# A change to a kernel

A Trainium2 kernel in Tile. Each change is traced through the code before it is run; then its result is given, and at the end why.

## The inputs

From the reference program:

~~~python
D_MODEL = 1024
BATCH = 1
SEQ = 2048
DEPTH = 1
DEC_BATCH = 8
DEC_SEQ = 4
PAST_LEN = 4096
PAGE_SIZE = 128
D_MIX = D_MODEL
N_HEADS_ATT = 8
HEAD_DIM = 64
D_ATT = N_HEADS_ATT * HEAD_DIM
N_GROUPS_SGU = 8
SGU_GROUP_DIM = 64
D_SGU = N_GROUPS_SGU * SGU_GROUP_DIM
CHUNK = 128
BRANCHES = ((128, 1), (512, 4), (2048, 16))
WINDOW = max(w for w, _ in BRANCHES)
Q_BLOCK = 128
N_BUCKETS = 32
MAX_DISTANCE = WINDOW
D_FF = -(-8 * D_MODEL // (3 * 256)) * 256
D_IN = 3 * D_ATT + 2 * D_SGU
EPS = 1e-6
NEG_INF = -1e30
kernel_name = "hymba_dilated_sgu_decoder_step"
_drawn_inputs = setup_inputs
def setup_inputs(seed: int = 0) -> dict:
    key = jax.random.key(seed)
    ks = jax.random.split(key, 20)
    wb = min(WINDOW, PAST_LEN)
    f32 = jnp.float32
    nrm = lambda k, shape: jax.random.normal(k, shape, dtype=f32)
    return {
        "x_prompt": nrm(ks[0], (BATCH, SEQ, D_MODEL)),
        "x_sample": nrm(ks[1], (DEC_BATCH, DEC_SEQ, D_MODEL)),
        "cache_k_win": nrm(ks[2], (DEPTH, DEC_BATCH, wb, N_HEADS_ATT, HEAD_DIM)),
        "cache_v_win": nrm(ks[3], (DEPTH, DEC_BATCH, wb, N_HEADS_ATT, HEAD_DIM)),
        "norm1_g": 1.0 + 0.02 * nrm(ks[4], (DEPTH, D_MODEL)),
        "w_in": nrm(ks[5], (DEPTH, D_MODEL, D_IN)) * D_MODEL ** -0.5,
        "sgu_ln_g": 1.0 + 0.02 * nrm(ks[6], (DEPTH, D_SGU)),
        "sgu_ln_b": 0.02 * nrm(ks[7], (DEPTH, D_SGU)),
        "sgu_w": nrm(ks[8], (DEPTH, N_GROUPS_SGU, CHUNK, CHUNK)) * CHUNK ** -0.5,
        "sgu_b": 1.0 + 0.02 * nrm(ks[9], (DEPTH, N_GROUPS_SGU, CHUNK)),
        "w_out": nrm(ks[10], (DEPTH, D_MIX, D_MODEL)) * D_MIX ** -0.5,
        "norm2_g": 1.0 + 0.02 * nrm(ks[11], (DEPTH, D_MODEL)),
        "w_gate": nrm(ks[12], (DEPTH, D_MODEL, D_FF)) * D_MODEL ** -0.5,
        "w_up": nrm(ks[13], (DEPTH, D_MODEL, D_FF)) * D_MODEL ** -0.5,
        "w_down": nrm(ks[14], (DEPTH, D_FF, D_MODEL)) * D_FF ** -0.5,
        "rel_bias": 0.5 * nrm(ks[15], (N_BUCKETS, N_HEADS_ATT)),
        "final_g": 1.0 + 0.02 * nrm(ks[16], (D_MODEL,)),
    }
def setup_inputs(seed=0):
    import zlib
    import numpy as np
    out = dict(_drawn_inputs(seed))
    spreads = {}
    factors = {'norm1_g': 2.871,
     'sgu_ln_g': 2.743,
     'sgu_ln_b': 2.849,
     'sgu_b': 4.716,
     'norm2_g': 4.571,
     'final_g': 2.854}
    for name, (base, spread) in spreads.items():
        noise = np.random.default_rng([zlib.crc32(name.encode()), seed]).standard_normal(out[name].shape)
        drawn = base * np.exp(spread * noise) if base else spread * noise
        out[name] = jnp.asarray(drawn.astype(out[name].dtype))
    for name, factor in factors.items():
        out[name] = (out[name] * factor).astype(out[name].dtype)
    return out
~~~

## The kernel

This version passes the check below. Parts that the changes do not touch are left out, as marked.

~~~python
import math
from contextlib import ExitStack
import numpy as np
import concourse.bass as bass
import concourse.tile as tile
from concourse import mybir
from concourse._compat import with_exitstack
from concourse.masks import make_identity
F32 = mybir.dt.float32
F32R = mybir.dt.float32r
AF = mybir.ActivationFunctionType
OP = mybir.AluOpType
# ... lines 13 to 16 left out
P = 128
T = 2048
NT = T // P
D = 1024
KD = D // P
H = 8
C = 64
DA = 512
FF = 2816
NF = FF // P
SB = 8
ST = 4
SR = SB * ST
# ... lines 30 to 33 left out
def dap(t, offset, pattern):
    return bass.AP(tensor=t.tensor, offset=t.offset + offset, ap=pattern)
# ... lines 36 to 40 left out
    def at(self, step, phase, fn, *args):
        self.events.append((step, self.PHASES.index(phase), self.n, fn, args))
        self.n += 1
# ... lines 44 to 49 left out
def hymba_step(ctx: ExitStack, tc: tile.TileContext, A: dict, O: dict):
# ... lines 51 to 54 left out
    dram = ctx.enter_context(tc.tile_pool(name="dram", bufs=1, space=DRAM))
# ... lines 56 to 67 left out
    v_d = dram.tile([T, H, 2, C], F32, name="v_d")
# ... lines 69 to 85 left out
    def small(tag, width, bufs, rows=P):
# ... lines 87 to 108 left out
    at = plan.at
# ... lines 110 to 142 left out
        half, ki, k = n // (5 * KD), n // KD % 5, n % KD
# ... lines 144 to 150 left out
        act.activation(wh, r, AF.Copy, scale=g1c[:, k:k + 1])
# ... lines 152 to 160 left out
        act.activation(x, x, AF.Square, accum_out=ss[:, t:t + 1])
# ... lines 162 to 190 left out
    xs = consts.tile([P, KD, 2 * SR], F32R, name="xs", tag="cats").rearrange("p k (a b) -> p k a b", a=2)
# ... lines 192 to 200 left out
    def sample_split():
        act.activation(mask["xn"], mask["xn"], AF.Square, accum_out=sss)
        rstd_of(rstds[:, 0:1], sss, D, 2 * SR, 1)
        dve.tensor_scalar(rstds[:, 1:2], rstds[:, 0:1], 0.125, None, op0=OP.mult)
        act.activation(xs[:, :, 0, :], mask["xr"], AF.Copy)
# ... lines 206 to 208 left out
    def products(half, ki, gi, k):
# ... lines 210 to 216 left out
        wh, wl = W[(half * 5 + ki) * KD + k]
        for j, t in enumerate(GROUPS[gi]):
# ... lines 219 to 221 left out
            pe.matmul(o[j], xl[:, k, :], wh, start=False, stop=(k == KD - 1))
        if len(GROUPS[gi]) == 2 and half == 0:
            for z, w_ in enumerate((wh, wl)):
                pe.matmul(o[2][0:2 * SR, :], xs[:, k].rearrange("p a b -> p (a b)"), w_, start=(k == 0 and z == 0),
                          stop=(k == KD - 1 and z == 1))
    zn = {}
    def scaled(key, ps, t):
        zn[key, t] = z = zn_tile()
        act.activation(z, ps, AF.Copy, scale=(rstdn if key == "q" else rstd)[:, t:t + 1])
    def transposed(which, key, t):
# ... lines 232 to 236 left out
        act.activation(thl[:, 0], pt, AF.Copy)
# ... lines 238 to 248 left out
    def store_values(t):
        sync.dma_start(v_d[t * P:(t + 1) * P], zn.pop(("vv", t)).bitcast(F32))
    def layer_norm_a(src, rows):
        st = small("bn", 6, 2, rows)
        mv = small("mv", 2, 3, rows)
        dve.bn_stats(st, src)
        dve.bn_aggr(mv, st)
        v = small("ln_v", 1, 3, rows)
        r = small("ln_r", 1, 3, rows)
        dve.tensor_scalar(v, mv[:, 1:2], EPS, None, op0=OP.add)
        act.activation(r, v, AF.Sqrt)
        return mv, v, r
    def layer_norm_b(src, rows, mv, v, r):
        newton(r, v)
        dve.scalar_tensor_tensor(src, src, mv[:, 0:1], lng[:rows], op0=OP.subtract, op1=OP.mult)
        act.activation(src, src, AF.Copy, scale=r)
        pool.tensor_add(src, src, lnb[:rows])
# ... lines 266 to 274 left out
    def scaled_u(ps, t):
        if t % 4 == 0:
            un[t // 4] = quad_tile()
        act.activation(un[t // 4][:, t % 4], ps, AF.Copy, scale=rstd[:, t:t + 1])
    def gates(g, g2):
        pt = ps_t(0)
        vh, vl = vn[g]
        for e in range(2):
            gg = g2 * 2 + e
            pg = pt[:, e * 256:(e + 1) * 256].rearrange("p (n c) -> p n c", n=4)
            for i, (w_, v_) in enumerate(((wg_h, vh), (wg_h, vl), (wg_l, vh))):
                pe.matmul(pg, w_[:, gg, :], v_[:, :, gg * C:(gg + 1) * C], start=(i == 0), stop=(i == 2))
        for e in range(2):
            gg = g2 * 2 + e
            u = un[g].rearrange("p n (g c) -> p n g c", g=H)[:, :, gg, :]
            dve.scalar_tensor_tensor(u, pt[:, e * 256:(e + 1) * 256].rearrange("p (n c) -> p n c", n=4),
                                     sgb[:, gg:gg + 1], u, op0=OP.add, op1=OP.mult)
    def gated(g, ct):
# ... lines 293 to 296 left out
        act.activation(so, pt, AF.Copy)
    def store_gated(g, ct):
        sync.dma_start(cat_d[DA + ct * P:DA + (ct + 1) * P, g * 512:(g + 1) * 512], zn.pop(("so", g, ct)))
    def sample_rows(kind, ps):
        sc = rstds[:, 1:2] if kind == "q" else rstds[:, 0:1]
        if kind in "ug":
            p = pair_tile(F32)
            t_, z = p[0:SR, 0], p[0:SR, 1]
        else:
            t_, z = zn_tile()[0:SR], zn_tile()[0:SR]
        act.activation(t_, ps[SR:2 * SR, :], AF.Copy, scale=sc[SR:2 * SR])
        dve.scalar_tensor_tensor(z, ps[0:SR, :], sc[0:SR], t_, op0=OP.mult, op1=OP.add)
# ... lines 309 to 311 left out
    def sample_store(kind):
        z = zn["s", kind]
        sync.dma_start(zs_d["qkv".index(kind)], z)
        if kind != "q":
            sync.dma_start(dap(O[kind + "s"], (WB - ST) * DA, [[WB * DA, SB], [DA, ST], [1, DA]]), z)
# ... lines 317 to 320 left out
    def sample_gate():
# ... lines 322 to 324 left out
        for gg in range(H):
            cs = slice(gg * C, (gg + 1) * C)
            pe.matmul(pg[0:SR, cs], wbd[:, gg, :], z[:, cs], start=True, stop=True)
        for gg in range(H):
            cs = slice(gg * C, (gg + 1) * C)
            dve.scalar_tensor_tensor(vns[:, cs], pg[0:SR, cs], sgbs[:, gg:gg + 1], vns[:, cs], op0=OP.add, op1=OP.mult)
        sync.dma_start(cs_d[:, DA:D], vns)
# ... lines 332 to 340 left out
    def table(c0, n, dst):
# ... lines 342 to 344 left out
        act.activation(l_, pt[0:H, 0:n], AF.Copy, scale=-1.0)
        sync.dma_start(dst, l_)
    def table_spread():
        sync.dma_start(b12_d, dap(l12_d, 127, [[768, H], [-1, P], [1, 640]]))
        sync.dma_start(b3_d, dap(l3_d, 127, [[256, H], [-1, P], [1, P]]))
# ... lines 350 to 363 left out
    hm = sp.tile([2 * SR, H, C], F32, name="hm")
    sel = sp.tile([2 * SR, ST], F32, name="sel")
    unit = {}
    def unit_load(key, src, zi, u, b, t):
# ... lines 368 to 372 left out
        if u == 0:
            n = NFAR + ST
            sync.dma_start(x[0:NFAR], dap(src, base + t * DA, [[16 * DA, NFAR], [1, DA]]))
            act.dma_start(x[NFAR:n], dap(src, base + 1920 * DA, [[DA, ST], [1, DA]]))
        elif u == 1:
            n = NMID
            sync.dma_start(x[0:n], dap(src, base + (1536 + t) * DA, [[4 * DA, n], [1, DA]]))
        else:
            n = P
            sync.dma_start(x[0:P - ST], dap(src, base + 1924 * DA, [[DA, P - ST], [1, DA]]))
            sync.dma_start(x[P - ST:P], zs_d[zi, b * ST:(b + 1) * ST, :])
        unit[key] = (x, n)
    def query_load(b, t):
        unit["q", b, t] = q = sp.tile([P, DA], F32, name="qb", tag="qv", bufs=2)
        act.dma_start(q, dap(zs_d, (b * ST + t) * DA, [[0, P], [1, DA]]))
# ... lines 388 to 403 left out
    def softmax_a(bg):
# ... lines 405 to 407 left out
        nm = small("nm", 3, 2)
        pp = S[:, :, bg * 4:bg * 4 + 4, :].rearrange("p u b t -> p u (b t)")
        dve.tensor_reduce(nm[:, 0:1], pt[:, 0:3 * P], axis=AX.X, op=OP.max)
        dve.tensor_scalar(nm[:, 1:2], nm[:, 0:1], -1.0, None, op0=OP.mult)
        act.activation(pp, pt[:, 0:3 * P].rearrange("p (u t) -> p u t", u=3), AF.Exp, bias=nm[:, 1:2], accum_out=nm[:, 2:3])
        unit["p", bg] = (pp, nm)
    def softmax_b(bg):
        pp, nm = unit["p", bg]
        dve.reciprocal(nm[:, 2:3], nm[:, 2:3])
        dve.tensor_scalar(pp, pp, nm[:, 2:3], None, op0=OP.mult)
    def softmax_c(bg):
# ... lines 419 to 423 left out
        act.activation(pT.rearrange("p u b t h -> p (u b t h)"), pt[:, 0:3 * P], AF.Copy)
    def probabilities(b):
        pT = unit["pT", b // 4]
        bi = b % 4
        for u in range(2):
            hi = bass.AP(tensor=z0.tensor, offset=z0.offset + u * ST * 2 * SR, ap=[list(z0.ap[0]), [2 * SR + H, ST], [1, H]])
            lo = bass.AP(tensor=z0.tensor, offset=z0.offset + u * ST * 2 * SR + SR, ap=[list(z0.ap[0]), [2 * SR + H, ST], [1, H]])
            dve.tensor_copy(hi, pT[:, u, bi])
            dve.tensor_sub(lo, pT[:, u, bi], hi.bitcast(F32))
    def near_probabilities(b):
        pT = unit["pT", b // 4]
        bi = b % 4
        unit["z1"] = z1 = sp.tile([P, 2, ST * H], F32R, name="z1", tag="z1", bufs=1)
        src = pT[:, 2, bi].rearrange("p t h -> p (t h)")
# ... lines 438 to 456 left out
    def sample_out_b():
# ... lines 458 to 460 left out
        act.activation(ao, pa[0:ST, :], AF.Copy)
# ... lines 462 to 473 left out
    for n in range(3, 2 * 5 * KD):
        need = n // KD * 24 + n % KD
# ... lines 476 to 484 left out
    n1 = [(0, 2), (1, 3), (3, 5), (5, 7), (7, 9), (9, 11), (11, 13), (13, 15)] + [(17 + 2 * i, 19 + 2 * i) for i in range(8)]
    for t, (a, b) in enumerate(n1):
        at(a, "misc", norm1_load, t)
        at(b, "out", norm1_square, t)
    for s0, a, b in ((6, 0, 3), (12, 3, 6), (16, 6, 8), (36, 8, 16)):
        at(s0, "early", norm1_scale, a, b)
# ... lines 491 to 503 left out
    for half in range(2):
        for ki, kind in enumerate(ORDER[half]):
            for gi, tiles in enumerate(GROUPS):
                start = ((half * 5 + ki) * 3 + gi) * 8
                for k in range(KD):
                    at(start + k, "values", products, half, ki, gi, k)
                e0 = start + 8
                last = e0 == 240
                key = (half, ki, gi)
                for j, tj in enumerate(tiles):
                    t = half * 8 + tj
                    e = e0 + (0 if last else 2 * j)
                    ps = lambda key=key, j=j: outs[key][j]
                    if kind == "u":
                        at(e, "out", lambda ps=ps, t=t: scaled_u(ps(), t))
                        continue
                    at(e, "early" if last else "out", lambda ps=ps, t=t, kind=kind: scaled(kind, ps(), t))
# ... lines 521 to 526 left out
                    elif kind == "v":
# ... lines 528 to 542 left out
                if half == 0 and gi == 2:
# ... lines 544 to 546 left out
                    elif kind == "g":
# ... lines 548 to 553 left out
    for i, (b, t, u) in enumerate(key_units):
# ... lines 555 to 563 left out
    at(151, "early", sample_bias)
    V0 = 160
    for bg in range(2):
        s0 = V0 - 8 + bg * 36
        at(s0, "turn", softmax_a, bg)
        at(s0 + 2, "early", softmax_b, bg)
        at(s0 + 3, "turn", softmax_c, bg)
    for b in range(SB):
        s0 = V0 + 19 * b // 2
        at(s0 - 3, "misc", near_probabilities, b)
        at(s0, "early", probabilities, b)
        for i, (u, t) in enumerate([(2, 0)] + [(u, t) for u in range(2) for t in range(ST)]):
            at(s0 + i - 3, "misc", unit_load, ("v", b, i), A["cache_v"], 2, u, b, t)
            at(s0 + i - 1, "out", value_unit_split, b, i, u, t)
            at(s0 + i, "out", value_unit, b, i, u, t)
        at(s0 + 9, "early", sample_out_a)
        at(s0 + 9, "out", sample_out_b)
        at(s0 + 10, "store", sample_out_c, b)
    plan.run(190)
    gate_stack.close()
    hev_stack = ExitStack()
    hev = hev_stack.enter_context(tc.tile_pool(name="hev", bufs=1, side="right", reuse_waits="tile"))
    B0 = 240
# ... lines 587 to 592 stand in the diff
        qk = hev if h % 2 == 0 else hod
        for nm, w_, parts in (("qh", 0, (0, 0)), ("k", 1, (0, 1)), ("ql", 0, (1, 1))):
            t_ = d[nm] = qk.tile([P, T], F32R, name=nm, tag="qk", bufs=3)
            for s in range(2):
                sync.dma_start(t_[s * C:(s + 1) * C, :].bitcast(F32), qk_d[w_, parts[s], rows, :])
                yield
        b3 = d["b3"] = hev.tile([P, P], F32, name="b3", tag="b3", bufs=2)
        sync.dma_start(b3, b3_d[h])
# ... lines 601 to 609 stand in the diff
        k0 = max(0, n - 4)
        nk = n + 1 - k0
        w = nk * P
        s = ps_s().rearrange("p a b -> p (a b)")
        n1 = 3 if nk == 5 else nk
        c0 = 512 - n1 * P
        segs = [(c0, 512, k0 * P)]
        if nk > n1:
            segs.append((512, 512 + (nk - n1) * P, (k0 + n1) * P))
        qs = slice(n * P, (n + 1) * P)
        for z, q in ((0, "qh"), (1, "ql")):
            for a, b_, t0 in segs:
                pe.matmul(s[:, a:b_], d[q][:, qs], d["k"][:, t0:t0 + b_ - a], start=(z == 0), stop=(z == 1))
        e = ap_.tile([P, 640], F32, name="e", tag="e", bufs=3)
        dve.tensor_tensor_reduce(e[:, 0:w], s[:, c0:c0 + w], d["b12"][:, 640 - w:640], 1.0, BIG,
                                 OP.add, OP.min, st[:, 0, n:n + 1])
        it.update(e=e, k0=k0, nk=nk, w=w)
    def band_exp(it):
        e, st, n, w = it["e"], it["st"], it["n"], it["w"]
        act.activation(e[:, 0:w], e[:, 0:w], AF.Exp, bias=st[:, 0, n:n + 1], scale=-1.0,
                       accum_out=st[:, 1, n:n + 1])
    def band_turn(it):
# ... lines 632 to 638 left out
        for a in range(0, nk, 3):
# ... lines 640 to 647 left out
            act.activation(hh, p3, AF.Copy)
# ... lines 649 to 652 left out
    def band_values(it, part):
        grp, d, G = it["grp"], it["d"], it["n"] // 4
        if part == 0:
# ... lines 656 to 658 left out
        L = len(order)
        for x in range(part * L // 3, (part + 1) * L // 3):
            i = order[x]
            j0, j1 = max(0, i - 4), min(3, i)
            for z, pp in ((0, "ph"), (1, "pl")):
                pe.matmul(o[:, j0 * P:(j1 + 1) * P].rearrange("p (a b) -> p a b", b=P), d["vb"][:, 4 * G - 4 + i, :],
                          grp[pp][:, 16 - 4 * i + 5 * j0:16 - 4 * i + 5 * j1 + 1:5, :],
                          start=(x == 0 and z == 0), stop=(x == L - 1 and z == 1))
    def band_out(it):
        ob = ap_.tile([P, 512], F32, name="ob", tag="ob", bufs=2)
        act.activation(ob, it["grp"]["o"], AF.Copy)
        it["ob"] = ob
    def band_store(it):
        G, h, ob = it["n"] // 4, it["h"], it["ob"]
        sync.dma_start(dap(o_d, h * C * T + G * 512, [[DA * T, 2], [T, C], [1, 512]]), ob)
    def strided_scores(it):
# ... lines 675 to 677 left out
        for a in range(4):
            qs = bass.ds(r4 * 4 + a, P, step=NT)
            pe.matmul(s[:, a * P:(a + 1) * P], d["qh"][:, qs], d["k"][:, qs], start=True, stop=False)
            pe.matmul(s[:, a * P:(a + 1) * P], d["ql"][:, qs], d["k"][:, qs], start=False, stop=True)
        for a in range(4):
            r = r4 * 4 + a
            dve.tensor_tensor_reduce(e[:, a, :], s[:, a * P:(a + 1) * P], d["b3"], 1.0, BIG,
                                     OP.add, OP.min, st[:, 2, r:r + 1])
        it["e"] = e
    def strided_exp(it):
        e, st, r4 = it["e"], it["st"], it["n"]
        for a in range(4):
            r = r4 * 4 + a
            act.activation(e[:, a, :], e[:, a, :], AF.Exp, bias=st[:, 2, r:r + 1], scale=-1.0,
                           accum_out=st[:, 3, r:r + 1])
    def strided_turn(it):
# ... lines 694 to 698 left out
        act.activation(eh, pt, AF.Copy)
        it.update(eh=eh, el=el, lo=[(el, pt, eh)])
    def strided_values(it):
        d, r4 = it["d"], it["n"]
        it["o"] = o = ps_o()
        for a in range(4):
            sl = slice(a * P, (a + 1) * P)
            pe.matmul(o[:, sl], d["vp"][:, r4 * 4 + a, :], it["eh"][:, sl], start=True, stop=False)
            pe.matmul(o[:, sl], d["vp"][:, r4 * 4 + a, :], it["el"][:, sl], start=False, stop=True)
    def strided_out(it):
        r4, grp = it["n"], it["grp"]
        if r4 == 0:
            grp["o3"] = ap_.tile([P, P, NT], F32, name="o3", tag="o3", bufs=1)
        rs = slice(r4 * 4, r4 * 4 + 4)
        act.activation(grp["o3"][:, :, rs].rearrange("p i r -> p r i"),
                       it["o"].rearrange("p (r i) -> p r i", r=4), AF.Copy)
    def strided_store(it):
        h, grp = it["h"], it["grp"]
        sync.dma_start(dap(o_d, (2 * DA + h * C) * T, [[DA * T, 2], [T, C], [1, T]]),
# ... lines 718 to 725 left out
    def stats_store(h, st):
        sync.dma_start(dap(st_d, h * 2 * T, [[P, 32], [1, P]]), st["sc"])
    def stats_load(h):
        s12[h] = hsmall("s12", 2 * NT, 2).rearrange("p (a t) -> p a t", a=2)
        sync.dma_start(s12[h], dap(st_d, h * 2 * T, [[NT, P], [T, 2], [1, NT]]))
    def weights_a(h, st):
        f = hsmall("f", 3 * NT, 2).rearrange("p (a t) -> p a t", a=3)
        dve.tensor_tensor(f[:, 2, :], s12[h][:, 0, :], st["t"][:, 2, :], op=OP.min)
# ... lines 734 to 737 left out
    def weights_b(h, st, f):
        m = f[:, 2, :]
        dd = hsmall("dd", 2 * NT, 2).rearrange("p (a t) -> p a t", a=2)
# ... lines 741 to 744 left out
        dve.tensor_mul(f[:, 0:2, :], f[:, 0:2, :], m.unsqueeze(1).broadcast_to([P, 2, NT]))
    def weights_store(h, f):
        sync.dma_start(dap(f_d, h * 2 * T, [[NT, P], [T, 2], [1, NT]]), f[:, 0:2, :])
    MC = 256
    def merge_tiles():
        return (ap_.tile([P, 4, MC], F32, name="mx", tag="mx", bufs=2), ap_.tile([P, 2, MC], F32, name="mf", tag="mf", bufs=2))
    def merge_load(mg, h, t0, tiles):
        x, ff = mg[t0] = tiles()
        w, row = x.shape[-1], h * C
        sync.dma_start(x, dap(o_d, row * T + t0, [[T, P], [DA * T, 4], [1, w]]))
        for e in range(2):
            sync.dma_start(ff[e * C:(e + 1) * C], dap(f_d, (h + e) * 2 * T + t0, [[0, C], [T, 2], [1, w]]))
    def merge(mg, t0, eng):
        x, ff = mg[t0]
# ... lines 759 to 763 left out
    def merge_store(mg, h, t0):
        x = mg.pop(t0)[0][:, 0, :]
        sync.dma_start(cat_d[h * C:h * C + P, t0:t0 + x.shape[-1]], x)
# ... lines 767 to 774 left out
    def sgu_load(u):
        tt = u % NT
        sgu["r", u] = r = raw_tile()
        sync.dma_start(r.rearrange("p (k t) -> p k t", k=4), cat_d[DA:D, tt * P:(tt + 1) * P].rearrange("(k p) t -> p k t", p=P))
    def sgu_split(u, eng):
# ... lines 780 to 784 left out
    def sgu_load_x(u):
        half, tt = u // NT, u % NT
        sgu["x", u] = x = zn_tile()
        sync.dma_start(x, A["x_prompt"][tt * P:(tt + 1) * P, half * 512:(half + 1) * 512])
    def sgu_part(u, k):
# ... lines 790 to 796 left out
    def sgu_out(u):
        x = sgu["x", u]
        dve.tensor_add(x, x, sgu.pop(u)["o"])
    def sgu_store(u):
        half, tt = u // NT, u % NT
        sync.dma_start(x1_d[tt * P:(tt + 1) * P, half * 512:(half + 1) * 512], sgu.pop(("x", u)))
    cats = consts.tile([P, KD, 2 * SR], F32R, name="cats", tag="cats")
# ... lines 804 to 806 left out
    def sgu_sample_cat():
# ... lines 808 to 812 left out
        pt3 = pt[:, 0:KD * SR].rearrange("p (k t) -> p k t", k=KD)
        act.activation(cats[:, :, 0:SR], pt3, AF.Copy)
# ... lines 815 to 824 left out
    def sgu_sample_out():
        x, ps = sgu["sx"], sgu["sp"]
        tmp = zn_tile()[0:SR]
        act.activation(tmp, ps[SR:2 * SR], AF.Copy)
# ... lines 829 to 832 left out
    def begin(h):
        loads[h] = load_head(h)
        sts[h] = dict(t=hsmall("st", 4 * NT, 3).rearrange("p (a t) -> p a t", a=4))
    def load(h):
        next(loads[h])
    def scores(it):
        it.update(d=heads[it["h"]], st=sts[it["h"]]["t"])
        (strided_scores if it["kind"] == "s" else band_scores)(it)
    items = []
    for h in range(H):
        grp, grp_s = {}, {}
        part_s = [dict(kind="s", h=h, n=r4, grp=grp_s) for r4 in range(4)]
        part_b = []
        for n in range(NT):
            if n % 4 == 0:
                grp = {}
            part_b.append(dict(kind="b", h=h, n=n, grp=grp))
        items += part_s + part_b if h else part_b[0:4] + part_s + part_b[4:]
    L = B0 + len(items) - 1
# ... lines 852 to 859 stand in the diff
        if it["kind"] == "s":
            at(x + 1, "exp", strided_exp, it)
            at(x + 3, "turn", strided_turn, it)
            at(x + 4, "low", low_parts, it)
            at(x + 4, "values", strided_values, it)
            at(x + 5, "out", strided_out, it)
            if n == 3:
                at(x + 6, "out", strided_store, it)
            continue
        at(x + 1, "exp", band_exp, it)
        at(x + 2, "turn", band_turn, it)
        at(x + 3, "low", low_parts, it)
        if n % 4 == 3:
            for part in range(3):
                at(x + 3 + part, "values", band_values, it, part)
            at(x + 6, "early" if n == NT - 1 or (h == 0 and n == 3) else "mid", band_out, it)
            at(x + 7, "early", band_store, it)
        if n == 2 and h < H - 1:
            at(x, "misc", begin, h + 1)
            for y in range(9):
                at(x + y, "misc", load, h + 1)
        if n == NT - 1:
            end = h == H - 1
            y = x + 3 if end else x + 4
            at(x + 3, "scores" if end else "misc", lambda h=h: stats(sts[h]))
            at(y, "misc", lambda h=h: stats_store(h, sts[h]))
            at(y + 2, "misc", stats_load, h)
            y = x + 7 if end else x + 10
# ... lines 888 to 890 left out
            if h % 2 == 1 and not end:
                mg = {}
                for ch in range(T // MC):
                    at(x + 14 + 4 * ch, "misc", merge_load, mg, h - 1, ch * MC, merge_tiles)
                    at(x + 17 + 4 * ch, "misc", merge, mg, ch * MC, pool)
                    at(x + 20 + 4 * ch, "misc", merge_store, mg, h - 1, ch * MC)
# ... lines 897 to 899 left out
    at(B0 + 19, "misc", sgu_sample_cat_load)
    at(B0 + 22, "scores", sgu_sample_cat)
    at(B0 + 22, "misc", sgu_sample_load, 0)
    at(B0 + 24, "scores", sgu_sample)
    at(B0 + 25, "scores", sgu_sample_out)
    at(B0 + 27, "misc", sgu_sample_store, 0)
    spots = [B0 + i for i, it in enumerate(items) if it["kind"] == "b" and it["n"] in (3, 7, 11)]
    del spots[NT + 1], spots[0]
    for u in range(2 * NT):
        if u == NT:
            for k in range(4):
                at(x0 + 8 + k, "misc", sgu_weight, 1, k)
                at(x0 + 10 + k, "out", sgu_weight_split, k)
            x1 = [B0 + i for i, it in enumerate(items) if it["n"] == NT - 1][5]
            at(x1 + 6, "misc", sgu_sample_load, 1)
# ... lines 915 to 934 stand in the diff
    hv = left.enter_context(tc.tile_pool(name="hv", bufs=1, reuse_waits="tile"))
    ap_ = left.enter_context(tc.tile_pool(name="attn", bufs=2, reuse_waits="tile"))
    T0 = L + 10
    plan.run(T0)
    left.close()
    hev_stack.close()
    fg = left.enter_context(tc.tile_pool(name="fg", bufs=4, reuse_waits="tile"))
    fw = left.enter_context(tc.tile_pool(name="fw", bufs=2, reuse_waits="tile"))
    fx = left.enter_context(tc.tile_pool(name="fx", bufs=2, reuse_waits="tile"))
    fc = left.enter_context(tc.tile_pool(name="fc", bufs=1, reuse_waits="tile"))
    TB = 8 * P + SR
    FC = 2
    def fraw():
        return fw.tile([P, 1024], F32, name="fr", tag="fr", bufs=2)
    def gate_tiles():
        return (fg.tile([P, 1024], F32R, name="gh", tag="gh", bufs=4), fg.tile([P, 1024], F32R, name="gl", tag="gl", bufs=4))
# ... lines 951 to 958 left out
    def later(n, fn, *args):
        due[clock[0] + n, len(seq)] = (fn, args)
        seq.append(0)
# ... lines 962 to 967 left out
    def load_gate(f):
        fs = slice(f * P, (f + 1) * P)
        gate[f] = []
        for src in (A["w_gate"], A["w_up"]):
            wh, wl = gate_tiles()
            w_ = fraw()
            sync.dma_start(w_.rearrange("p (k c) -> p k c", k=KD), src[:, fs].rearrange("(k p) c -> p k c", p=P))
            roll(1)
            split_sb(wh, wl, w_)
            gate[f].append((wh, wl))
    def load_down(f):
        dh = fl.tile([P, 1024], F32R, name="dh", tag="dh", bufs=2)
        dl = fl.tile([P, 1024], F32R, name="dl", tag="dl", bufs=2)
# ... lines 981 to 985 left out
    class Block:
        def __init__(self, b0, b1):
            self.b0, self.nt = b0, b1 - b0
            self.last = b1 == NT
            self.rows = [P] * self.nt + ([SR] if self.last else [])
            self.acc, self.wo, self.cat, self.raw = {}, {}, {}, {}
    def load_acc(B, i):
        if B.rows[i] == P:
            B.acc[i] = fc.tile([P, D], F32, name="acc%d" % i, tag="acc%d" % i)
            t0 = (B.b0 + i) * P
            sync.dma_start(B.acc[i], x1_d[t0:t0 + P, :])
        else:
            B.acc[i] = fl.tile([2 * SR, D], F32, name="accs", tag="accs")
            dve.memset(B.acc[i][SR:2 * SR], 0.0)
            sync.dma_start(B.acc[i][0:SR], x1s_d)
    def load_wo(B, half, k2):
        B.raw[half, k2] = w_ = fraw()
        sync.dma_start(w_.rearrange("p (a c) -> p a c", a=2),
                       A["w_out"][k2 * 2 * P:(k2 + 1) * 2 * P, half * 512:(half + 1) * 512].rearrange("(a p) c -> p a c", p=P))
    def split_wo(B, half, k2, tiles, eng_lo):
        wh, wl = tiles
# ... lines 1007 to 1012 stand in the diff
            t0 = (B.b0 + i + a) * P
            sync.dma_start(w_[:, a, 0:nk], cat_d[0:nk * P, t0:t0 + P].rearrange("(k p) t -> p k t", p=P))
    def split_cat(B, i, nk=4, eng_lo=None, between=False):
        if between:
            c = fc.tile([P, KD, TB], F32R, name="cx", tag="xh2").rearrange("p a b -> p (a b)")
            ch, cl = (c[:, z * D:(z + 1) * D].rearrange("p (a k t) -> p a k t", a=2, k=4) for z in range(2))
        else:
            ch = fx.tile([P, 2, 4, P], F32R, name="ch", tag="hh", bufs=2)
            cl = fx.tile([P, 2, 4, P], F32R, name="cl", tag="hl", bufs=2)
        split_sb(ch[:, :, 0:nk], cl[:, :, 0:nk], B.raw.pop(i)[:, :, 0:nk], eng_lo=eng_lo)
        B.cat[i, "hi"], B.cat[i, "lo"] = ch, cl
        for a in range(2):
            for k in range(4):
                B.cat[i + a, k] = (ch[:, a, k, :], cl[:, a, k, :])
    def out_unit(B, i, half, ks=range(4)):
# ... lines 1028 to 1030 left out
        for k in ks:
            first, last = k == ks[0], k == ks[-1]
            wh, wl = B.wo[half, k]
            if B.rows[i] == P:
# ... lines 1035 to 1037 left out
                pe.matmul(ps, cl, wh, start=False, stop=last)
            else:
                pe.matmul(ps[0:2 * SR], cats[:, k, :], wh, start=first, stop=False)
                pe.matmul(ps[0:2 * SR], cats[:, k, :], wl, start=False, stop=last)
        if B.rows[i] == P:
            dve.tensor_add(B.acc[i][:, hs], B.acc[i][:, hs], ps)
        else:
            tmp = fl.tile([P, 512], F32, name="tmp", tag="sg", bufs=2)[0:SR]
            act.activation(tmp, ps[SR:2 * SR, :], AF.Copy)
            dve.tensor_add(B.acc[i][0:SR, hs], B.acc[i][0:SR, hs], ps[0:SR])
            dve.tensor_add(B.acc[i][0:SR, hs], B.acc[i][0:SR, hs], tmp)
        if half == 1 and ks[-1] == 3:
            later(1 if B.last else NORM_AT[i] - clock[0], norm2_a, B, i)
    def rms_a(B, i):
        n = B.rows[i]
        xn = fx.tile([P, D], F32, name="xn2", tag="xn2", bufs=2)
        s1 = fl.tile([P, 3], F32, name="s1", tag="s1", bufs=4)
        act.activation(xn[:n], B.acc[i][:n], AF.Square, accum_out=s1[:n, 0:1])
        return xn, s1
    def rms_b(s1, n):
        dve.tensor_scalar(s1[:n, 1:2], s1[:n, 0:1], 1.0 / D, EPS, op0=OP.mult, op1=OP.add)
        act.activation(s1[:n, 2:3], s1[:n, 1:2], AF.Sqrt)
    def rms_c(s1, n):
        v, r = s1[:n, 1:2], s1[:n, 2:3]
        newton(r, v)
        return r
    def norm2_a(B, i):
        n = B.rows[i]
        xn, s1 = rms_a(B, i)
        later(1, rms_b, s1, n)
        later(2, norm2_b, B, i, xn, s1)
    def norm2_b(B, i, xn, s1):
        n = B.rows[i]
        r = rms_c(s1, n)
        dve.scalar_tensor_tensor(xn[:n], B.acc[i][:n], r, gain[0][:n], op0=OP.mult, op1=OP.mult)
        later(1, norm2_c, B, i, xn)
    def norm2_c(B, i, xn):
        n = B.rows[i]
        for kk in range(2):
# ... lines 1077 to 1082 left out
            act.activation(hh, p3, AF.Copy)
            dve.tensor_sub(B.xl[:, kk * 4:kk * 4 + 4, i * P:i * P + n], p3, hh.bitcast(F32))
    def gate_unit(B, f, a, b):
        n = b - a
        (gh, gl), (uh, ul) = gate[f]
        hh, hl, hs_ = B.h[f % FC]
        ps = ps_s()
        for q_, (wh, wl) in enumerate(((gh, gl), (uh, ul))):
            for k in range(KD):
                if k % 4 == 0:
                    tick()
                ks = slice(k * P, (k + 1) * P)
                pe.matmul(ps[:, q_, 0:n], wh[:, ks], B.xh[:, k, a:b], start=(k == 0), stop=False)
                pe.matmul(ps[:, q_, 0:n], wh[:, ks], B.xl[:, k, a:b], start=False, stop=False)
                pe.matmul(ps[:, q_, 0:n], wl[:, ks], B.xh[:, k, a:b], start=False, stop=(k == KD - 1))
        sg = fl.tile([P, 512], F32, name="sg", tag="sg", bufs=2)
        act.activation(sg[:, 0:n], ps[:, 0, 0:n], AF.Silu)
        dve.tensor_mul(sg[:, 0:n], sg[:, 0:n], ps[:, 1, 0:n])
        m = min(b, B.nt * P) - a
        split_sb(hh[:, a:a + m], hl[:, a:a + m], sg[:, 0:m], eng_hi=dve)
        if m < n:
            split_sb(hs_[:, 0:SR], hs_[:, SR:2 * SR], sg[:, m:n], eng_hi=dve)
    def down_unit(B, wd, i):
        tick()
        nr = P if B.rows[i] == P else 2 * SR
        for half in range(2):
            cs = slice(half * 512, (half + 1) * 512)
            ps = ps_o()
            for z in range(FC):
                dh, dl = wd[z]
                hh, hl, hs_ = B.h[z]
                if B.rows[i] == P:
                    ts = slice(i * P, (i + 1) * P)
                    ops = ((hh[:, ts], dh), (hh[:, ts], dl), (hl[:, ts], dh))
                else:
                    ops = ((hs_, dh), (hs_, dl))
                for y, (l_, r_) in enumerate(ops):
                    pe.matmul(ps[0:nr], l_, r_[:, cs], start=(z == 0 and y == 0),
                              stop=(z == FC - 1 and y == len(ops) - 1))
            dve.tensor_add(B.acc[i][0:nr, cs], B.acc[i][0:nr, cs], ps[0:nr])
# ... lines 1123 to 1139 stand in the diff
            sync.dma_start(O["yp"][t0:t0 + P, :], y)
        else:
            sync.dma_start(O["ys"], y[0:SR])
    blocks = [Block(0, 8), Block(8, NT)]
    NORM_AT = (15, 16, 18, 19, 21, 22, 24, 25)
    B = blocks[0]
    gain = []
    turnover = {}
    mg = {}
    def start():
        for half in range(2):
            for k2 in range(2):
                turnover[half, k2] = gate_tiles()
        m = fc.tile([P, KD, TB], F32, name="mlast", tag="xl2").rearrange("p a b -> p (a b)")
# ... lines 1154 to 1157 left out
    def last_load(ch):
        x, ff = turnover["m", ch]
        mg[ch * 512] = (x, ff)
        sync.dma_start(x, dap(o_d, (H - 2) * C * T + ch * 512, [[T, P], [DA * T, 4], [1, 512]]))
    def last_factors(ch):
        x, ff = turnover["m", ch]
        for e in range(2):
            sync.dma_start(ff[e * C:(e + 1) * C], dap(f_d, (H - 2 + e) * 2 * T + ch * 512, [[0, C], [T, 2], [1, 512]]))
# ... lines 1166 to 1170 left out
    at(T0, "early", start)
    for s, e, half, k2, eng in ((0, 2, 0, 0, dve), (0, 2, 0, 1, pool), (2, 4, 1, 0, dve), (4, 6, 1, 1, pool)):
        at(T0 + s, "misc", load_wo, B, half, k2)
        at(T0 + e, "out", lambda half=half, k2=k2, eng=eng: split_wo(B, half, k2, turnover[half, k2], eng))
    for i, s, e, x, eng in ((0, 2, 4, 8, dve), (2, 4, 6, 9, dve), (4, 9, 14, 14, pool), (6, 11, 16, 16, pool)):
        at(T0 + s, "misc", load_cat, B, i, 3)
        at(T0 + e, "out", split_cat, B, i, 3, dve)
        at(T0 + x, "out", last_split, i, eng)
        for a in range(2):
            at(T0 + s, "misc", load_acc, B, i + a)
    for ch, eng in ((0, dve), (1, pool)):
        at(T0, "misc", last_load, ch)
        at(T0 + 1, "misc", last_factors, ch)
        at(T0 + 4, "misc", last_merge, ch, eng)
# ... lines 1185 to 1191 stand in the diff
    plan.run(T0 + 8)
    right.close()
    fl = right.enter_context(tc.tile_pool(name="fl", bufs=1, side="right", reuse_waits="tile"))
    for nm in ("norm2_g", "final_g"):
        g_ = fl.tile([P, D], F32, name=nm, tag=nm)
        sync.dma_start(g_, dap(A[nm], 0, [[0, P], [1, D]]))
        gain.append(g_)
    B.xh = fc.tile([P, KD, TB], F32R, name="xh2", tag="xh2")
    B.xl = fc.tile([P, KD, TB], F32R, name="xl2", tag="xl2")
    plan.run(step - 2)
    load_gate(0)
    plan.run(10 ** 9)
    mg.clear()
    def merge_tiles_late():
        x = fx.tile([P, D], F32, name="mx2", tag="xn2", bufs=2).rearrange("p (a t) -> p a t", a=4)
        return x, fl.tile([P, 512], F32, name="mf2", tag="mf", bufs=2).rearrange("p (a t) -> p a t", a=2)
    for bi, B in enumerate(blocks):
        if bi:
            B.xh = fc.tile([P, KD, TB], F32R, name="xh2", tag="xh2")
# ... lines 1211 to 1218 stand in the diff
                        load_gate(0)
                    for a in range(2):
                        out_unit(B, i + a, half)
# ... lines 1222 to 1227 stand in the diff
                B.h = []
                for z in range(FC):
                    hh = fx.tile([P, 8 * P], F32R, name="hh", tag="hh", bufs=2)
# ... lines 1231 to 1262 stand in the diff
        else:
            later(5, load_acc, nb, B.nt)
    roll(len(pieces))
    left.close()
    right.close()
def _bucket(dist):
    me = 16
    df = np.maximum(dist, 1).astype(np.float32)
    large = me + (np.log(df / np.float32(me)) / np.float32(math.log(2048 / me)) * np.float32(16)).astype(np.int32)
    return np.where(dist < me, dist, np.minimum(large, 31))
def _count(d, branches):
    n = np.zeros(d.shape, np.int64)
# ... lines 1275 to 1285 left out
def _shape_constants():
# ... lines 1287 to 1303 left out
    headmask = np.repeat((rr[:, None] % H == np.arange(H)[None, :]).astype(np.float32), C, axis=1)
# ... lines 1305 to 1307 left out
_OUT = {"yp": (T, D), "ys": (SR, D), "kp": (T, DA), "vp": (T, DA), "ks": (SB, WB, DA), "vs": (SB, WB, DA),
        "sv": (SR, DA)}
def _arrays(inp):
    f = {k: np.asarray(v) for k, v in inp.items()}
    a = {
        "x_prompt": f["x_prompt"].reshape(T, D),
        "x_promptT": f["x_prompt"].reshape(T, D).T,
        "x_sample": f["x_sample"].reshape(SR, D),
        "x_sampleT": f["x_sample"].reshape(SR, D).T,
        "cache_k": f["cache_k_win"].reshape(SB, WB, DA),
        "cache_v": f["cache_v_win"].reshape(SB, WB, DA),
        "norm1_c": f["norm1_g"].reshape(KD, P).T,
# ... lines 1320 to 1330 left out
        "final_g": f["final_g"].reshape(1, D),
# ... lines 1332 to 1334 left out
def kernel(**inputs):
# ... lines 1336 to 1348 left out
    return (o["yp"].reshape(1, T, D), o["ys"].reshape(SB, ST, D), o["kp"].reshape(1, 1, T, H, C),
            o["vp"].reshape(1, 1, T, H, C), o["ks"].reshape(1, SB, WB, H, C), o["vs"].reshape(1, SB, WB, H, C),
            o["sv"].reshape(1, SB, ST, DA))
~~~

## The check

Each version is built for the chip and then run in the instruction-level simulator with its race detector on. The run must end, and the outputs must be finite and agree with the reference within bounds. A version can fail by a data race, a semaphore race, a deadlock, NaN or inf, wrong values, a read of memory that it has not written, or a refusal by the build. The simulator fills memory that was never written with NaN and refuses most reads of bytes that still belong to an earlier tile. Tile gives a tile its slot at its first write; tiles of one tag take their slots in the order in which the code first writes them, while other ready work may be reordered; a deadlock over slots is found when the kernel is built.

## Change 1, to the kernel above

~~~diff
--- before.py
+++ after.py
@@ -587,6 +587,10 @@
     def hsmall(tag, width, bufs, rows=P):
         return hev.tile([P, width], F32, name=tag, tag=tag, bufs=bufs)[:rows]
     heads, loads, sts, fs = {}, {}, {}, {}
+    def value_tile(n):
+        if n % 3 == 1:
+            return hev.tile([P, NT, 2 * C], F32R, name="ve", tag="v", bufs=1)
+        return hv.tile([P, NT, 2 * C], F32R, name="v", tag="v", bufs=2)
     def load_head(h):
         d = heads[h] = {}
         rows = slice(h * C, (h + 1) * C)
@@ -601,9 +605,17 @@
         b12 = d["b12"] = hev.tile([P, 640], F32, name="b12", tag="b12", bufs=2)
         sync.dma_start(b12, b12_d[h])
         yield
-        for nm, pat in (("vp", [[NT * H * 2 * C, P], [H * 2 * C, NT]]), ("vb", [[H * 2 * C, P], [P * H * 2 * C, NT]])):
-            t_ = d[nm] = hv.tile([P, NT, 2 * C], F32R, name=nm, tag="v", bufs=3)
-            sync.dma_start(t_.bitcast(F32), dap(v_d, h * 2 * C, pat + [[1, 2 * C]]))
+        if h == 0:
+            t_ = d["vb"] = value_tile(2 * h + 1)
+            for n0, n1 in ((0, 10), (10, NT)):
+                sync.dma_start(t_[:, n0:n1].bitcast(F32), dap(v_d, n0 * P * H * 2 * C, [[H * 2 * C, P], [P * H * 2 * C, n1 - n0], [1, 2 * C]]))
+                yield
+        t_ = d["vp"] = value_tile(2 * h)
+        sync.dma_start(t_.bitcast(F32), dap(v_d, h * 2 * C, [[NT * H * 2 * C, P], [H * 2 * C, NT], [1, 2 * C]]))
+        yield
+        if h > 0:
+            t_ = d["vb"] = value_tile(2 * h + 1)
+            sync.dma_start(t_.bitcast(F32), dap(v_d, h * 2 * C, [[H * 2 * C, P], [P * H * 2 * C, NT], [1, 2 * C]]))
             yield
     def band_scores(it):
         d, st, n = it["d"], it["st"], it["n"]
@@ -852,8 +864,9 @@
     at(222, "misc", begin, 0)
     for y in range(7):
         at((222, 222, 224, 224, 226, 226, 228)[y], "misc", load, 0)
+    at(232, "misc", load, 0)
     for y in range(2):
-        at(B0 + 3 + y, "early", load, 0)
+        at(B0 + 3, "early", load, 0)
     for i, it in enumerate(items):
         x, h, n = B0 + i, it["h"], it["n"]
         at(x, "scores", scores, it)
@@ -915,20 +928,24 @@
             at(x1 + 8, "scores", sgu_sample)
             at(x1 + 9, "scores", sgu_sample_out)
             at(x1 + 11, "out", sgu_sample_store, 1)
-        tail = u >= len(spots)
-        if tail:
-            x0 = L + 3 + u - len(spots)
-            steps = (1, 2, 2, 2, 2, 3, 4, 1)
+        if u < len(spots):
+            x0 = spots[u]
+            at(x0, "misc", sgu_load, u)
+            at(x0 + 2, "out", sgu_split, u, pool)
+            at(x0 + 2, "misc", sgu_load_x, u)
+            for part, y in enumerate((5, 6, 6, 7)):
+                at(x0 + y, "values", sgu_part, u, part)
+            at(x0 + 8, "out", sgu_out, u)
+            at(x0 + 9, "out", sgu_store, u)
         else:
-            x0 = spots[u]
-            steps = (2, 5, 6, 6, 7, 8, 9, 2)
-        at(x0, "misc", sgu_load, u)
-        at(x0 + steps[0], "out", sgu_split, u, None if tail else pool)
-        at(x0 + steps[7], "misc", sgu_load_x, u)
-        for part in range(4):
-            at(x0 + steps[1 + part], "values", sgu_part, u, part)
-        at(x0 + steps[5], "out", sgu_out, u)
-        at(x0 + steps[6], "out", sgu_store, u)
+            x0 = L + 6 + u - len(spots)
+            at(x0 - 3, "misc", sgu_load, u)
+            at(x0 - 1, "scores", sgu_split, u, None)
+            at(x0 - 1, "misc", sgu_load_x, u)
+            for part in range(4):
+                at(x0, "values", sgu_part, u, part)
+            at(x0, "out", sgu_out, u)
+            at(x0 + 1, "early", sgu_store, u)
     plan.run(B0)
     left.close()
     hod = left.enter_context(tc.tile_pool(name="hod", bufs=1, reuse_waits="tile"))
@@ -1007,6 +1024,8 @@
         split_sb(wh, wl, B.raw.pop((half, k2)), eng_lo=eng_lo)
         for a in range(2):
             B.wo[half, 2 * k2 + a] = (wh[:, a * 512:(a + 1) * 512], wl[:, a * 512:(a + 1) * 512])
+    def split_wo_of(B, half, k2):
+        split_wo(B, half, k2, gate_tiles(), dve)
     def load_cat(B, i, nk=4):
         B.raw[i] = w_ = fraw().rearrange("p (a k t) -> p a k t", a=2, k=4)
         for a in range(2):
@@ -1123,17 +1142,24 @@
     def final_a(B, i):
         n = B.rows[i]
         if n == SR:
-            tm2 = fx.tile([P, D], F32, name="tm2", tag="xn2", bufs=2)[0:SR]
-            act.activation(tm2, B.acc[i][SR:2 * SR], AF.Copy)
-            dve.tensor_add(B.acc[i][0:SR], B.acc[i][0:SR], tm2)
-        y, s1 = rms_a(B, i)
+            y = fx.tile([P, D], F32, name="xn2", tag="xn2", bufs=2)
+            act.activation(y[0:SR], B.acc[i][SR:2 * SR], AF.Copy)
+            dve.tensor_add(B.acc[i][0:SR], B.acc[i][0:SR], y[0:SR])
+        else:
+            y = B.y[:, i * D:(i + 1) * D]
+        s1 = fl.tile([P, 3], F32, name="s1", tag="s1", bufs=4)
+        act.activation(y[:n], B.acc[i][:n], AF.Square, accum_out=s1[:n, 0:1])
         later(1, rms_b, s1, n)
         later(2, final_b, B, i, y, s1)
     def final_b(B, i, y, s1):
         n = B.rows[i]
         r = rms_c(s1, n)
-        dve.scalar_tensor_tensor(y[:n], B.acc[i][:n], r, gain[1][:n], op0=OP.mult, op1=OP.mult)
-        later(1, final_store, B, i, y)
+        if i < B.nt - 2 or not B.last:
+            act.activation(y[:n], B.acc[i][:n], AF.Copy, scale=r)
+            pool.tensor_mul(y[:n], y[:n], gain[1][:n])
+        else:
+            dve.scalar_tensor_tensor(y[:n], B.acc[i][:n], r, gain[1][:n], op0=OP.mult, op1=OP.mult)
+        later(2, final_store, B, i, y)
     def final_store(B, i, y):
         if B.rows[i] == P:
             t0 = (B.b0 + i) * P
@@ -1185,7 +1211,7 @@
     units = [(i, half, range(3), 1) for i0 in (0, 2) for half in range(2) for i in (i0, i0 + 1)]
     units += [(i, half, (3,), (half + i) % 2) for i in range(4) for half in range(2)]
     units += [(i, half, range(4), 1) for i0 in (4, 6) for half in range(2) for i in (i0, i0 + 1)]
-    step = T0 + 5
+    step = T0 + 6
     for i, half, ks, n in units:
         at(step, "values", out_unit, B, i, half, ks)
         step += n
@@ -1211,8 +1237,9 @@
             B.xl = fc.tile([P, KD, TB], F32R, name="xl2", tag="xl2")
             for i in range(0, B.nt, 2):
                 if i + 2 < B.nt:
-                    load_cat(B, i + 2)
                     split_cat(B, i + 2)
+                    if i + 4 < B.nt:
+                        later(2, load_cat, B, i + 4)
                 for half in range(2):
                     if half == 1 and i + 2 == B.nt:
                         out_unit(B, B.nt, 0)
@@ -1222,6 +1249,8 @@
             out_unit(B, B.nt, 1)
         ncol = B.nt * P + (SR if B.last else 0)
         step = SL if B.last else 512
+        slices = [(a, a + step) for a in range(0, ncol, step)]
+        nb = None if B.last else blocks[bi + 1]
         wd = {}
         for f in range(NF):
             if f % FC == 0:
@@ -1231,32 +1260,47 @@
                     hl = fx.tile([P, 8 * P], F32R, name="hl", tag="hl", bufs=2)
                     hs_ = fl.tile([P, 2 * SR], F32R, name="hs", tag="hs", bufs=4) if B.last else None
                     B.h.append((hh, hl, hs_))
-            if f + 1 < NF:
+            if f != 1 and f + 1 < NF:
                 load_gate(f + 1)
             wd[f % FC] = load_down(f)
-            if not bi and 1 <= f <= 4:
-                t0 = 1024 + (f - 1) * MC
+            if nb and 2 <= f <= 5:
+                t0 = 1024 + (f - 2) * MC
                 merge_load(mg, H - 2, t0, merge_tiles_late)
                 later(4, merge, mg, t0, pool)
                 later(8, merge_store, mg, H - 2, t0)
-            for a in range(0, ncol, step):
-                gate_unit(B, f, a, a + step)
+            if f == NF - 1 and nb:
+                for k2 in range(2):
+                    later(1 + k2, load_wo, nb, 0, k2)
+                    later(4 + k2, split_wo_of, nb, 0, k2)
+            if f == 1:
+                for a, b in slices:
+                    gate_unit(B, 0, a, b)
+                    if b == ncol:
+                        load_gate(2)
+                    gate_unit(B, 1, a, b)
+            elif f > 1:
+                for a, b in slices:
+                    gate_unit(B, f, a, b)
             if f % FC == FC - 1:
                 end = f == NF - 1
-                nb = blocks[bi + 1] if end and bi + 1 < len(blocks) else None
-                if nb:
-                    for half in range(2):
+                rows = list(range(len(B.rows)))
+                if end:
+                    B.y = fc.tile([P, KD, TB], F32, name="yl", tag="xl2").rearrange("p a b -> p (a b)")
+                    if B.last:
+                        rows = rows[-1:] + rows[:-1]
+                    else:
                         for k2 in range(2):
-                            load_wo(nb, half, k2)
-                            split_wo(nb, half, k2, gate_tiles(), dve if k2 else pool)
-                    load_cat(nb, 0)
-                    split_cat(nb, 0, between=True)
-                for i in range(len(B.rows)):
+                            later(1, load_wo, nb, 1, k2)
+                            later(3 + k2, split_wo_of, nb, 1, k2)
+                        later(4, load_cat, nb, 0)
+                        later(6, load_cat, nb, 2)
+                        later(7, split_cat, nb, 0, 4, None, True)
+                for i in rows:
                     down_unit(B, wd, i)
                     if end:
                         later(1, final_a, B, i)
                         if nb:
-                            later(5, load_acc, nb, i)
+                            later(4, load_acc, nb, i)
         if B.last:
             for _ in range(6):
                 tick()
~~~

### Trace

1. The hunks, in order.
 - `value_tile`: tag "v" of `hv` drops from 3 to 2 slots. A new tag "ve", 1 slot of 16*128*4 = 8192 bytes per partition, goes into `hev`.
 - `load_head`: head 0 loads `vb` first, in two DMAs, then `vp`. Other heads keep `vp`, then `vb`.
 - Schedule: one `load` of head 0 at 232, two at `B0 + 3`.
 - SGU tail: `x0` becomes `L + 6 + ...`, with new phases for split and store.
 - `split_wo_of` is new.
 - `final_a`/`final_b`: `y` lies in `B.y` (tag "xl2"), scaling moves to ScalarE plus GpSimd, and the store is delayed by 2.
 - First `out_unit` step: `T0 + 6`.
 - Block 2: `load_cat` is deferred through `later`.
 - f loop: the gate units of f=0 run at f=1, merges run at f=2..5, next-block weights load through `later`, and the rows of the last block are rotated.

2. Does the generator run dry? q/k tiles give 3*2 = 6 yields and `b12` a 7th. Head 0 adds 2 for `vb` and 1 for `vp`, 10 in all. The calls are 7 at 222..228, 1 at 232 and 2 at 243, also 10. Heads 1..7 give 7+1+1 = 9 against `for y in range(9)`. Every `next` stops on a yield.

3. Is `hv` defined at step 232? It is created after `plan.run(B0)`. The call there is `value_tile(1)`; 1 % 3 == 1 selects `hev`, opened after `plan.run(190)`. `value_tile(0)` for `vp` comes at 243, when `hv` exists.

4. Slot reuse. Indices 1,4,7,10,13 use "ve"; 0,2,3,5,6,8,9,... use "v". Index 3 takes the slot of 0, 5 that of 2, 6 that of 3, and 4 that of 1. Three slots in rotation also paired n with n-3, so no tile waits for a different predecessor. Head 0 writing 1 before 0 touches separate tags.

5. `vb` addresses. The offset `n0 * P * H * 2 * C` equals n0 times the n step, and h = 0 adds nothing. Counts 10 and 6 fill `t_[:, 0:10]` and `t_[:, 10:16]`, which covers the tile. First use: item n=3 of head 0 is at 243, so `band_values` starts at 246, after both halves. `strided_values` for r4=0 is at 244+4 = 248, after `vp` at 243.

6. Is `v_d` stored before these reads are emitted? The old code read all of it (`vp`) at `B0 + 3`, "early", so the second half and `vp` read at a step where a whole read already stood. Tiles 0..9 at 232: even if v were the last kind, its half-1 groups start at 216, with e0 = 224, and tile 9 is scaled at 226 provided the first group holds three tiles. The `store_values` step is left out, so the margin up to 232 is unseen; no printed line contradicts it.

7. Space. After B0, `hev` plus `hv` is unchanged in total (24 KiB of value tiles). From 190 to 240 `hev` grows by 8 KiB beside pools that are left out, so that total cannot be formed.

8. SGU tail. `spots` has 24 - 2 = 22 entries, so u = 22..31 and x0 = L+6..L+15. Load is at L+3.., the same as before. Parts ("values") and `sgu_out` ("out") now share a step, so "values" must precede "out" in `PHASES`, a line left out. The last store is at L+16; `right.close()` follows `plan.run(T0 + 8)`, which is L+18. `sgu_weight` uses `x0` of u=15, still assigned in the spot branch.

9. Units start at T0+6 = L+16, after the last SGU parts at L+15. Do inputs still arrive? `split_wo(1,1)` at T0+6 serves units from T0+8. `last_split` at T0+8 and 9 precedes the k=3 units from T0+14. Cat 4 (T0+14) overlaps readers of cat 0 emitted up to T0+16. Its split waits for that slot's release, and those matmuls need nothing from cat 4 and no `ps_o` slot freed behind the split, so there is no cycle.

10. f=0 emits no gate unit; f=1 runs (0,s),(1,s) per slice. `B.h` is made at f=0 with both pairs. `gate[1]` is loaded at f=0. Does `load_gate(2)` always run? Block 0: slices end at 512 and 1024 = `ncol`. Last block: `sg[:, m:n]` must fit 32 columns of `hs_`, so the final b is 1024+32 = 1056 = `ncol`. It does run. "gh" has four slots: gates 0 and 1 fill them, and gate 2 is written after the last read of gate 0 is emitted. f=2 loads gate 3 over gate 1.

11. Does slice 1 read `B.xh` before `norm2_c` is emitted? Eight ticks now precede it, against four before, so it is later relative to the norms.

12. End of block 0, f=21. The gate units give 2*4 = 8 ticks; `load_wo` is due at +1,+2 and the half-0 splits at +4,+5, into gate[20]'s slots. Down units give 8 more ticks: `load_wo` half 1 at +1, splits at +3,+4 (gate[21]'s slots), `load_cat` 0 at +4, 2 at +6, `split_cat` 0 at +7. All run before block 2. In "fr", cat 0 is loaded after the wo10 split is emitted, and cat 2 after wo11's. The positional arguments `nb, 0, 4, None, True` give `between=True`.

13. Block 2: `split_cat(2)` pops raw[2], loaded at +6. Raw[4] is due 2 ticks later, and four `out_unit` calls intervene before `split_cat(4)`. Their tick is on omitted lines, but `NORM_AT[i] - clock[0]` only makes sense if the clock advances there. Raw[6] is the same, and i+4 = 8 is skipped.

14. `B.y`: 8*1056 = 8448 columns against 8*1024 used. It takes the "xl2" slot after the last gate unit's reads. For row 7 with down tick c: `final_a` c+1, `final_b` c+3, store c+5. Block 2's first `norm2_c`, which writes the new `B.xl`, is four ticks after the third `out_unit`, about c+7. So no access of `B.y` follows the next tile's first write. `load_acc` at c+4 follows `final_b` at c+3, which reads the old `acc`.

15. Operands of `final_b`: `scale=r` is a `[P,1]` SBUF value, and `pool.tensor_mul` has only SBUF tensors; the Trainium skill says GpSimd cannot access PSUM, and none is used. Row 8: `y[0:SR]` is written before it is added, then overwritten by Square, and `ys` stores `y[0:SR]`. In the last block row 7's store is due at c+5, within the six closing ticks.

16. Merges at f=2..5: t0 = 1024..1792, the same four chunks, stored long before block 2 loads `cat_d`.

17. Weighing: no fault follows from the printed lines. The riskiest new access is the early read of `v_d` tiles 0..9 at 232, which rests on unseen stores. The reuse of "xl2" by `B.y` closes with `later(2, final_store, B, i, y)` falling before `norm2_c`. Unseen space before B0 and the phase order are the remaining doubts. A pass is expected.

Verdict before the run: it passes the check (chance of passing: 77 in 100).

### Result

The version passed the check.

## Why change 1 passed

A near version deadlocked:

~~~text
DeadlockException: Deadlock detected!
Tile ve_5703 (needed by I-5704, InstDMACopy from kernel.py::620) is waiting for a slot of tag 'v' of pool 'hev' (bufs=1); all of that tag's slots are held by ve_5340.
If the tiles on a line above must be live at the same time, raise bufs= for their tag or give some of them another tag.
  line 1368, in kernel: with tile.TileContext(nc) as tc:
~~~

From that version to this one (the hunks that bear on the fault; 6 others are left out):

~~~diff
--- before.py
+++ after.py
@@ -588,8 +588,6 @@
         return hev.tile([P, width], F32, name=tag, tag=tag, bufs=bufs)[:rows]
     heads, loads, sts, fs = {}, {}, {}, {}
-    value_tiles = [0]
-    def value_tile():
-        value_tiles[0] += 1
-        if value_tiles[0] % 3 == 1:
+    def value_tile(n):
+        if n % 3 == 1:
             return hev.tile([P, NT, 2 * C], F32R, name="ve", tag="v", bufs=1)
         return hv.tile([P, NT, 2 * C], F32R, name="v", tag="v", bufs=2)
@@ -609,13 +607,13 @@
         yield
         if h == 0:
-            t_ = d["vb"] = value_tile()
+            t_ = d["vb"] = value_tile(2 * h + 1)
             for n0, n1 in ((0, 10), (10, NT)):
                 sync.dma_start(t_[:, n0:n1].bitcast(F32), dap(v_d, n0 * P * H * 2 * C, [[H * 2 * C, P], [P * H * 2 * C, n1 - n0], [1, 2 * C]]))
                 yield
-        t_ = d["vp"] = value_tile()
+        t_ = d["vp"] = value_tile(2 * h)
         sync.dma_start(t_.bitcast(F32), dap(v_d, h * 2 * C, [[NT * H * 2 * C, P], [H * 2 * C, NT], [1, 2 * C]]))
         yield
         if h > 0:
-            t_ = d["vb"] = value_tile()
+            t_ = d["vb"] = value_tile(2 * h + 1)
             sync.dma_start(t_.bitcast(F32), dap(v_d, h * 2 * C, [[H * 2 * C, P], [P * H * 2 * C, NT], [1, 2 * C]]))
             yield
~~~

The easiest place to break was the slot that head 1's `vb` inherits. `value_tile(2 * h + 1)` gives it index 3, a `hv` tile that takes the slot of index 0, head 0's `vp`. Head 0's strided items stand at 244 to 247, so the last read of that `vp` is emitted at 247+4 = 251. Head 1's `vb` load comes at 242+8 = 250, so the wait is short. The earlier passing kernel got the same pairing from one tag "v" with three slots, of which head 0's `vp` frees its own before its `vb` does.

The near version counted calls. Head 0 calls for `vb` first, so head 1's `vb` is call 4, and 4 % 3 == 1 puts it in the one slot of tag "v" in `hev`, which head 0's `vb` holds. That tile is read until the band item n=15 at 259, last part 259+3+2 = 264. The message names this pair: line 620 is the `vb` load under `if h > 0`, waiting on tag 'v' of `hev` with bufs=1.

What closes the cycle is likely `sgu_load` at 251, queued on sync behind the blocked load, with `sgu_part` from 256 on the TensorE queue ahead of the later band matmuls; the message does not name it.

The rule, that one slot cannot take a tile whose predecessor still has readers stuck behind it, comes from the message and the code.

On a chip. No chip run of this version is shown, and a pass in the simulator leaves that open.

The trace in hindsight. Step 4 decided it: fixed indices keep n paired with n-3, even though head 0 writes index 1 before index 0. It stopped short of the read steps, 251 against 264, that show why the pairing matters.

Steps 1 and 4 are wrong on one point: they treat "ve" as a tag. It is the tile's name; the tag is "v" in both pools, as the message says for `hev`, and the slots are separate because the pools `hev` and `hv` are. The pairing in step 4 still holds. 

The pass settles the doubts, for this simulator, about the `v_d` stores before 232 (step 6), space before `B0` (step 7) and phase order in the SGU tail (step 8). Steps 6, 7, 8, 10 (the value of `SL`), 13 and 14 (ticks in `out_unit`) rested on left-out lines or inference.

To carry over. When a change reorders the first writes of tiles that rotate through few slots, compute for each tile which predecessor it inherits and at which step that one's last reader is emitted. A counter in call order and an index fixed by role can give different predecessors.
